# A change to a kernel

A Trainium2 kernel in Tile. Each change is traced through the code before it is run; then its result is given, and at the end why.

## The inputs

From the reference program:

~~~python
D_MODEL = 1024
BATCH = 1
SEQ = 512
DEPTH = 2
GRID_W = 64
CTX_LEN = 256
EPS = 1e-6
GDN_HEADS = 8
GDN_DK = 64
GDN_DV = 64
GDN_KEY_W = GDN_HEADS * GDN_DK
GDN_VAL_W = GDN_HEADS * GDN_DV
CONV_W = 2 * GDN_KEY_W + GDN_VAL_W
CONV_K = 5
CHUNK = 64
MLA_HEADS = 8
QK_NOPE = 64
QK_ROPE = 32
V_DIM = 64
Q_LORA = 256
KV_LORA = 128
ROPE_THETA = 10000.0
AXIS_DIM = QK_ROPE // 2
Q_BLOCK = 128
MIX_WIDTH = GDN_VAL_W + MLA_HEADS * V_DIM
FFN_HIDDEN = -(-8 * D_MODEL // (3 * 256)) * 256
IN_SPLITS = (CONV_W, GDN_VAL_W, 2 * GDN_HEADS, 2 * GDN_HEADS, Q_LORA, KV_LORA, QK_ROPE)
IN_COLS = sum(IN_SPLITS)
kernel_name = 'hybrid_gdn_mla_dit_block'
_drawn_inputs = setup_inputs
def setup_inputs(seed: int = 0) -> dict:
    key = jax.random.key(seed)
    ks = jax.random.split(key, 24)
    f32 = jnp.float32
    def nrm(k, shape, fan_in, scale=1.0):
        return jax.random.normal(k, shape, f32) * (scale * fan_in ** -0.5)
    def gain(k, shape):
        return 1.0 + 0.02 * jax.random.normal(k, shape, f32)
    dt = jnp.exp(jax.random.uniform(ks[9], (DEPTH, 2, GDN_HEADS), f32, math.log(1e-3), math.log(1e-1)))
    return {
        'x': jax.random.normal(ks[0], (BATCH, SEQ, D_MODEL), f32),
        'c': jax.random.normal(ks[1], (BATCH, D_MODEL), f32),
        'ctx': jax.random.normal(ks[2], (BATCH, CTX_LEN, D_MODEL), f32),
        'c_ctx': jax.random.normal(ks[3], (D_MODEL,), f32),
        'w_mod': nrm(ks[4], (DEPTH, D_MODEL, 6 * D_MODEL), D_MODEL, 0.5),
        'b_mod': 0.02 * jax.random.normal(ks[5], (DEPTH, 6 * D_MODEL), f32),
        'norm1_g': gain(ks[6], (DEPTH, D_MODEL)),
        'norm2_g': gain(ks[7], (DEPTH, D_MODEL)),
        'w_in': nrm(ks[8], (DEPTH, D_MODEL, IN_COLS), D_MODEL),
        'conv_w': nrm(ks[10], (DEPTH, CONV_K, CONV_W), CONV_K),
        'a_log': jnp.log(jax.random.uniform(ks[11], (DEPTH, 2, GDN_HEADS), f32, 1.0, 16.0)),
        'dt_bias': dt + jnp.log(-jnp.expm1(-dt)),
        'gdn_norm_g': gain(ks[12], (DEPTH, GDN_DV)),
        'q_norm_g': gain(ks[13], (DEPTH, Q_LORA)),
        'w_uq': nrm(ks[14], (DEPTH, Q_LORA, MLA_HEADS * (QK_NOPE + QK_ROPE)), Q_LORA),
        'kv_norm_g': gain(ks[15], (DEPTH, KV_LORA)),
        'w_ukv': nrm(ks[16], (DEPTH, KV_LORA, MLA_HEADS * (QK_NOPE + V_DIM)), KV_LORA),
        'w_out': nrm(ks[17], (DEPTH, MIX_WIDTH, D_MODEL), MIX_WIDTH),
        'w_gate': nrm(ks[18], (DEPTH, D_MODEL, FFN_HIDDEN), D_MODEL),
        'w_up': nrm(ks[19], (DEPTH, D_MODEL, FFN_HIDDEN), D_MODEL),
        'w_down': nrm(ks[20], (DEPTH, FFN_HIDDEN, D_MODEL), FFN_HIDDEN),
        'final_norm_g': gain(ks[21], (D_MODEL,)),
    }
def setup_inputs(seed=0):
    import zlib
    import numpy as np
    out = dict(_drawn_inputs(seed))
    spreads = {}
    factors = {'norm1_g': 8.0,
     'norm2_g': 6.546,
     'gdn_norm_g': 8.0,
     'q_norm_g': 8.0,
     'kv_norm_g': 8.0,
     'final_norm_g': 2.742}
    for name, (base, spread) in spreads.items():
        noise = np.random.default_rng([zlib.crc32(name.encode()), seed]).standard_normal(out[name].shape)
        drawn = base * np.exp(spread * noise) if base else spread * noise
        out[name] = __import__('jax').numpy.asarray(drawn.astype(out[name].dtype))
    for name, factor in factors.items():
        out[name] = (out[name] * factor).astype(out[name].dtype)
    return out
~~~

## The kernel

This version passes the check below. Parts that the changes do not touch are left out, as marked.

~~~python
from contextlib import ExitStack
import numpy as np
import concourse.bass as bass
import concourse.tile as tile
from concourse import mybir
from concourse._compat import with_exitstack
F32 = mybir.dt.float32
F32R = mybir.dt.float32r
AF = mybir.ActivationFunctionType
ALU = mybir.AluOpType
AX = mybir.AxisListType
PSUM = bass.MemoryType.PSUM
DRAM = bass.MemoryType.DRAM
P = 128
D = 1024
KD = 8
NC_ = 256
NL = 512
T = NC_ + NL
DEPTH = 2
HID = 2816
NH = 22
EPS = 1e-6
GRID_W = 64
GROUPS = ((0, 8), (8, 7), (15, 7))
SLOT = 776
C_ID, C_ONE, C_BLKM, C_BLK1, C_TRIF, C_TRIB, C_SEL, C_MSK = 0, 128, 256, 384, 512, 640, 768, 776
C_COS, C_SIN = 780, 780 + T
NCONST = 780 + 2 * T
B_MOD, N1, N2, CW, AL, DT, GN, QN, KN, FN = 0, 48, 56, 64, 124, 132, 140, 141, 143, 144
NSMALL = 152
@with_exitstack
def trunk_kernel(ctx, tc, xin, cc, wmod, small, win, wuq, wuk, wuv, wout, wgu, wdn, cst, out, dbg=None):
    nc = tc.nc
    V, A, G, PE = nc.vector, nc.scalar, nc.gpsimd, nc.tensor
    def pool(name, bufs=1, space=None):
        kw = {} if space is None else {"space": space}
        return ctx.enter_context(tc.tile_pool(name=name, bufs=bufs, **kw))
    cp = pool("const")
    sp = pool("slots")
    wp = pool("weights")
    mp = pool("small", 2)
    pa = pool("pa", 2, PSUM)
    pb = pool("pb", 2, PSUM)
    pc = pool("pc", 2, PSUM)
    dp = pool("dram", 1, DRAM)
    uid = [0]
    def nm(s):
        uid[0] += 1
        return f"{s}_{uid[0]}"
    BUFS = {"x": 8, "h": 16, "g": 22, "s": 4}
    def slot(tag, dt=F32, w=T):
        width = SLOT if tag != "s" else 1024
        t = sp.tile([P, width], dt, name=nm(tag), tag=tag, bufs=BUFS[tag])
        return t[:, 0:w]
    def psA():
        return pa.tile([P, 1024], F32, name=nm("psA"), tag="A")
    def psB():
        return pb.tile([P, 512], F32, name=nm("psB"), tag="B")
    def psC():
        return pc.tile([P, 512], F32, name=nm("psC"), tag="C")
    def sm(shape, tag, dt=F32, bufs=1):
        return mp.tile(shape, dt, name=nm(tag), tag=tag, bufs=bufs)
    def tt(out, a, b, op=ALU.mult, e=None):
        (e or V).tensor_tensor(out=out, in0=a, in1=b, op=op)
    def ts(out, a, s1, s2=None, op0=ALU.mult, op1=ALU.add, e=None):
        if s2 is None:
            (e or V).tensor_scalar(out=out, in0=a, scalar1=s1, scalar2=None, op0=op0)
        else:
            (e or V).tensor_scalar(out=out, in0=a, scalar1=s1, scalar2=s2, op0=op0, op1=op1)
    def stt(out, a, s, b, op0, op1):
        V.scalar_tensor_tensor(out=out, in0=a, scalar=s, in1=b, op0=op0, op1=op1)
    def act(out, a, f, **kw):
        A.activation(out, a, f, **kw)
    def cpy(out, a):
        act(out, a, AF.Copy)
    MUL, ADD, SUB = ALU.mult, ALU.add, ALU.subtract
    def dump(name, ap):
        if dbg is not None and name in dbg:
            nc.gpsimd.dma_start(out=dbg[name], in_=ap)
    cst_t = cp.tile([P, NCONST], F32, name="cst")
    nc.sync.dma_start(out=cst_t, in_=cst)
    ident = cst_t[:, C_ID:C_ID + P]
    ones_k = cst_t[:, C_ONE:C_ONE + P]
    blk_mean = cst_t[:, C_BLKM:C_BLKM + P]
    blk_one = cst_t[:, C_BLK1:C_BLK1 + P]
    tri_f = cst_t[:, C_TRIF:C_TRIF + P]
    tri_b = cst_t[:, C_TRIB:C_TRIB + P]
    sel = cst_t[:, C_SEL:C_SEL + 8]
    m0 = cst_t[:, C_MSK:C_MSK + 1]
    m1 = cst_t[:, C_MSK + 1:C_MSK + 2]
    nm0 = cst_t[:, C_MSK + 2:C_MSK + 3]
    nm1 = cst_t[:, C_MSK + 3:C_MSK + 4]
    cos_t = cst_t[:, C_COS:C_COS + T]
    sin_t = cst_t[:, C_SIN:C_SIN + T]
    ident_r = cp.tile([P, P], F32R, name="ident_r")
    cpy(ident_r, ident)
    smalls = []
    for l in range(DEPTH):
        t = cp.tile([P, NSMALL], F32, name=f"small{l}")
        nc.sync.dma_start(out=t, in_=small[l])
        smalls.append(t)
    eps_t = cp.tile([P, 4], F32, name="eps")
    G.memset(eps_t[:, 0:1], EPS)
    G.memset(eps_t[:, 1:2], 64 * 4 * EPS * EPS)
    G.memset(eps_t[:, 2:3], 4 * EPS)
    x = []
    for k in range(KD):
        t = slot("x")
        nc.sync.dma_start(out=t, in_=xin[k])
        x.append(t)
    cct = cp.tile([P, KD, 2], F32, name="cct")
    nc.sync.dma_start(out=cct, in_=cc)
    sc = cp.tile([P, KD, 32], F32, name="sc")
    G.memset(sc, 0.0)
    act(sc[:, :, 0:2], cct, AF.Silu)
    def load_raw(src, n):
        raw = wp.tile([P, 1024], F32, name=nm("wr"), tag="wr", bufs=3)
        nc.sync.dma_start(out=raw[:, 0:n], in_=src)
        return raw[:, 0:n]
    def load_w(src, n):
        raw = load_raw(src, n)
        hi = wp.tile([P, 1024], F32R, name=nm("wh"), tag="wh", bufs=2)[:, 0:n]
        lo = wp.tile([P, 1024], F32R, name=nm("wl"), tag="wl", bufs=2)[:, 0:n]
        cpy(hi, raw)
        tt(lo, raw, hi, SUB)
        return hi, lo
    def split(src, hi, lo):
        cpy(hi, src)
        tt(lo, src, hi, SUB)
    def gemm(w, xs, ps, t0, n, off=0):
        hi, lo = w
        nk = len(xs)
        for a in range(0, n, 512):
            m = min(512, n - a)
            o = ps[:, off + a:off + a + m]
            cnt = 0
            for k in range(nk):
                wk = slice(k * P, (k + 1) * P)
                for ww, xx in ((hi, xs[k][0]), (hi, xs[k][1]), (lo, xs[k][0])):
                    PE.matmul(o, ww[:, wk], xx[:, t0 + a:t0 + a + m], start=cnt == 0, stop=cnt == 3 * nk - 1)
                    cnt += 1
    def pipelined(items, load, use, depth=1):
        items = list(items)
        q = []
        for i in range(min(depth, len(items))):
            q.append(load(items[i]))
        for i, it in enumerate(items):
            if i + depth < len(items):
                q.append(load(items[i + depth]))
            use(it, q.pop(0))
    def mod_vectors(l):
        modt = sm([P, 48, 2], "mod", bufs=2)
        for g in range(3):
            ps = psB()
            for k in range(KD):
                halves = [load_raw(wmod[l, k * P:(k + 1) * P, (2 * g + i) * 1024:(2 * g + i + 1) * 1024], 1024) for i in range(2)]
                for j in range(4):
                    PE.matmul(ps[32 * j:32 * j + 32, :], sc[:, k, :], halves[j // 2][:, 512 * (j % 2):512 * (j % 2) + 512],
                              start=k == 0, stop=k == KD - 1, tile_position=(0, 32 * j))
            rows = slot("s", w=512)
            cpy(rows, ps)
            pt = psC()
            for i in range(4):
                PE.matmul(pt[:, 8 * i:8 * i + 8], rows[:, P * i:P * i + P], sel, start=True, stop=True)
            o = modt[:, 16 * g:16 * g + 16, :].rearrange("p (j i) r -> p i j r", j=4)
            b = smalls[l][:, B_MOD + 16 * g:B_MOD + 16 * g + 16].rearrange("p (j i) -> p i j", j=4)
            tt(o, pt[:, 0:32].rearrange("p (i j r) -> p i j r", i=4, j=4), b.unsqueeze(3).to_broadcast([P, 4, 4, 2]), ADD)
        al = sm([P, 2, KD, 2], "al", bufs=2)
        for i, (scale, gain) in enumerate(((8, N1), (32, N2))):
            ts(al[:, i], modt[:, scale:scale + 8, :], 1.0, op0=ADD)
            tt(al[:, i], al[:, i], smalls[l][:, gain:gain + KD].unsqueeze(2).to_broadcast([P, KD, 2]))
        return modt, al
    def rstd(src, w, scale, bias, tag="g"):
        q = slot(tag, w=w)
        l = slot(tag, w=w)
        ts(q, src, scale, bias)
        act(l, q, AF.Ln)
        act(l, l, AF.Exp, scale=-0.5)
        t = slot(tag, w=w)
        act(t, l, AF.Square)
        tt(t, q, t)
        ts(t, t, -0.5, 1.5)
        tt(l, l, t)
        return l
    def rms_stats(chunks, t0, w, scale, tag="g"):
        acc = None
        for k, c in enumerate(chunks):
            sq = slot(tag, w=w)
            act(sq, c[:, t0:t0 + w], AF.Square)
            if acc is None:
                acc = sq
            else:
                tt(acc, acc, sq, ADD)
        ps = psA()
        for a in range(0, w, 512):
            m = min(512, w - a)
            PE.matmul(ps[:, a:a + m], ones_k, acc[:, a:a + m], start=True, stop=True)
        return rstd(ps[:, 0:w], w, scale, EPS, tag)
    SEGS = ((0, NC_, 1), (NC_, NL, 0))
    def modulated(xs, al, modt, shift, t0):
        w = T - t0
        r = rms_stats(xs, t0, w, 1.0)
        hs = []
        for k in range(KD):
            t = slot("g", w=w)
            tt(t, xs[k][:, t0:], r)
            for s0, n, i in SEGS:
                if s0 >= t0:
                    ts(t[:, s0 - t0:s0 - t0 + n], t[:, s0 - t0:s0 - t0 + n], al[:, k, i:i + 1], modt[:, shift + k, i:i + 1])
            hi, lo = slot("h", F32R), slot("h", F32R)
            split(t, hi[:, t0:], lo[:, t0:])
            hs.append((hi, lo))
        return hs
    def residual(xk, ps, off, gates, k, t0):
        for s0, n, i in SEGS:
            if s0 >= t0:
                stt(xk[:, s0:s0 + n], ps[:, s0 - t0 + off:s0 - t0 + off + n], gates[:, k, i:i + 1], xk[:, s0:s0 + n], MUL, ADD)
    def tok(c):
        return 64 * c if c < 4 else 258 + 64 * (c - 4)
    def gates(l, ab):
        s = smalls[l]
        pt = psB()
        pv = pt[:, 0:192].rearrange("p (c n) -> p c n", n=16)
        for c in range(12):
            for hp in range(2):
                PE.matmul(pv[64 * hp:64 * hp + 64, c, :], ab[32 * hp:32 * hp + 32, 64 * c:64 * c + 64],
                          ident[32 * hp:32 * hp + 32, 32 * hp:32 * hp + 16], start=True, stop=True, tile_position=(32 * hp, 64 * hp))
        z = sm([P, 2, 8, 12], "gz", bufs=1)
        pr = pt[:, 0:192].rearrange("p (c k n) -> p k n c", k=2, n=8)
        tt(z[:, 0], pr[:, 0], s[:, DT:DT + 8].unsqueeze(2).to_broadcast([P, 8, 12]), ADD)
        ts(z[:, 1], pr[:, 1], -1.0)
        e = sm([P, 2, 8, 12], "ge", bufs=1)
        stt(e, z, -1.0, z, MUL, ALU.max)
        act(e, e, AF.Exp, scale=-1.0)
        r = sm([P, 2, 8, 12], "gr", bufs=1)
        ts(r, e, 2.0, op0=ADD)
        V.reciprocal(out=r, in_=r)
        tt(e, e, r)
        tt(r, e, e)
        p = sm([P, 2, 8, 12], "gp", bufs=1)
        ts(p, r, 1.0 / 17, 1.0 / 15)
        for n in (13, 11, 9, 7, 5, 3, 1):
            tt(p, p, r)
            ts(p, p, 1.0 / n, op0=ADD)
        tt(p, p, e)
        ts(z, z, 0.0, op0=ALU.max)
        stt(z, p, 2.0, z, MUL, ADD)
        ea = sm([P, 8], "gea", bufs=1)
        act(ea, s[:, AL:AL + 8], AF.Exp)
        g = sm([P, 96], "gg", bufs=1)
        stt(g.rearrange("p (a c) -> p a c", c=12), z[:, 0], -1.0, ea.unsqueeze(2).to_broadcast([P, 8, 12]), MUL, MUL)
        pg = psB()
        PE.matmul(pg[:, 0:48], tri_f, g[:, 0:48], start=True, stop=True)
        PE.matmul(pg[:, 48:96], tri_b, g[:, 48:96], start=True, stop=True)
        PE.matmul(pg[:, 96:192], blk_one, g, start=True, stop=True)
        gc = sm([P, 2, 96], "gc")
        cpy(gc.rearrange("p a b -> p (a b)"), pg[:, 0:192])
        eg = sm([P, 96], "eg")
        act(eg, gc[:, 0], AF.Exp)
        gl = sm([P, 96], "gl")
        act(gl, gc[:, 1], AF.Exp)
        ekl = sm([P, 96], "ekl")
        tt(ekl, gc[:, 1], gc[:, 0], SUB)
        tt(ekl, ekl, z[:, 1].rearrange("p a c -> p (a c)"), SUB)
        act(ekl, ekl, AF.Exp)
        gcb = sm([P, 96], "gcb")
        tt(gcb, gc[:, 0], z[:, 1].rearrange("p a c -> p (a c)"), ADD)
        pr = psB()
        PE.matmul(pr[0:96, 0:P], gc[:, 0], ident, start=True, stop=True)
        gt = sm([96, P], "gt")
        cpy(gt, pr[0:96, 0:P])
        scr = dp.tile([2, 96, 64], F32, name=nm("gscr"), tag=nm("gscr"))
        nc.gpsimd.dma_start(out=scr.rearrange("h u i -> u h i"), in_=gt.rearrange("u (h i) -> u h i", h=2))
        return dict(eg=eg, gl=gl, ekl=ekl, gcb=gcb, scr=scr)
    def conv(l, ps, chunk, t0):
        raw = slot("g", w=774)
        G.memset(raw[:, 258:260], 0.0)
        G.memset(raw[:, 772:774], 0.0)
        if t0 == 0:
            G.memset(raw[:, 0:2], 0.0)
            cpy(raw[:, 2:258], ps[:, 0:256])
        cpy(raw[:, 260:772], ps[:, 256 - t0:768 - t0])
        a0 = 0 if t0 == 0 else 258
        w = 770 - a0
        acc = slot("g", w=770)
        cw = smalls[l][:, CW + 5 * chunk:CW + 5 * chunk + 5]
        o = acc[:, a0:]
        ts(o, raw[:, a0:a0 + w], cw[:, 0:1])
        for j in range(1, 5):
            stt(o, raw[:, a0 + j:a0 + j + w], cw[:, j:j + 1], o, MUL, ADD)
        act(raw[:, a0:a0 + w], o, AF.Tanh, scale=0.5)
        stt(o, raw[:, a0:a0 + w], 1.0, o, ADD, MUL)
        return acc
    def u3(t):
        return t.rearrange("p (c i) -> p c i", i=64)
    def gdn(l, hj, kf, qf, vf, gt, c0, o_t):
        eg, gl, ekl, gcb, scr = gt["eg"], gt["gl"], gt["ekl"], gt["gcb"], gt["scr"]
        def col(t, d, n=64):
            return t[:, 48 * d + 12 * hj:48 * d + 12 * hj + 12]
        def cb(ap, n=64):
            return ap.unsqueeze(2).to_broadcast([P, ap.shape[1], n])
        gb = []
        for d in range(2):
            t = slot("g")
            u0 = 48 * d + 12 * hj
            for hp in range(2):
                src = scr[hp, u0:u0 + 12, :].rearrange("u i -> (u i)")
                nc.gpsimd.dma_start(out=t[64 * hp:64 * hp + 64, :], in_=src.partition_broadcast(64))
            gb.append(t)
        kt = slot("g")
        vs = slot("g")
        sq = slot("g")
        ssq = sm([P, 12], "ssq")
        for a, b in ((0, 8), (8, 12)):
# ... lines 316 to 322 left out
        V.tensor_reduce(out=ssq, in_=u3(sq), axis=AX.X, op=ADD)
# ... lines 324 to 327 left out
        act(rr, lw, AF.Exp, scale=-0.5)
# ... lines 329 to 391 left out
        V.transpose(out=bd[:, 384:768], in_=bt)
        L = slot("s", w=1024)
        L3 = L.rearrange("p (i j) -> p i j", j=32)
        V.transpose(out=L3, in_=bd.rearrange("p (u i) -> p i u", i=32))
        M = slot("s", w=1024)
# ... lines 397 to 407 left out
        V.transpose(out=x1.rearrange("p (u r) -> p r u", r=32), in_=M3)
        V.transpose(out=x2.rearrange("p (u s) -> p s u", s=32), in_=M.rearrange("p (r s) -> p s r", s=32))
# ... lines 410 to 444 left out
        S = None
        done = set()
        for st in range(12):
# ... lines 448 to 461 left out
            if not last:
# ... lines 463 to 467 left out
                for d in range(2):
                    o = pk[:, 64 * d:64 * d + 64]
                    if S is None:
                        cpy(S2[:, d, :], o)
                    else:
                        u = 48 * d + 12 * hj + cs[d]
                        stt(S2[:, d, :], S[:, d, :], gl[:, u:u + 1], o, MUL, ADD)
            if st * 1 >= 4 or c0 == 0:
                po = psC()
                for d in range(2):
                    c = cs[d]
                    for hp in range(2):
                        s = slice(64 * hp, 64 * hp + 64)
                        o = po[s, 64 * d:64 * d + 64]
                        if S is not None:
                            PE.matmul(o, S[s, d, :], u3(qg[d])[s, c, :], start=True, stop=False)
                        PE.matmul(o, vn[s, d, :], u3(qk[d])[s, c, :], start=S is None, stop=True)
                for d in range(2):
                    c = cs[d]
                    dst = o_t[:, 64 * c:64 * c + 64]
                    o = po[:, 64 * d:64 * d + 64]
                    if c in done:
                        tt(dst, dst, o, ADD)
                    else:
                        cpy(dst, o)
                        done.add(c)
            S = S2
    def mla(l, cq, ckv, kr, qt0, yt):
        s = smalls[l]
        r = rms_stats([ckv], 0, T, 8.0, "h")
        t = slot("h")
        stt(t, ckv, s[:, KN:KN + 1], r, MUL, MUL)
        kvh = (slot("h", F32R), slot("h", F32R))
        split(t, *kvh)
        nq = T - qt0
        r = rms_stats(cq, qt0, nq, 4.0, "h")
        cqh = []
        for k in range(2):
            t = slot("h", w=nq)
            stt(t, cq[k][:, qt0:], s[:, QN + k:QN + k + 1], r, MUL, MUL)
            hi, lo = slot("h", F32R), slot("h", F32R)
            split(t, hi[:, qt0:], lo[:, qt0:])
            cqh.append((hi, lo))
        krh = (slot("g", F32R), slot("g", F32R))
        t = slot("g")
        tt(t[0:32, :], kr[64:96, :], cos_t[64:96, :])
        t2 = slot("g")
        tt(t2[0:32, :], kr[96:128, :], sin_t[96:128, :])
        tt(t[0:32, :], t[0:32, :], t2[0:32, :], ADD)
        cpy(krh[0][0:32, :], t[0:32, :])
        tt(krh[1][0:32, :], t[0:32, :], krh[0][0:32, :], SUB)
        qrh = []
        for i in range(2):
            wa = load_w(wuq[l, 4 + i], 256)
            wb = load_w(wuq[l, 6 + i], 256)
            pA, pB = psA(), psA()
            gemm(wa, cqh, pA, qt0, nq)
            gemm(wb, cqh, pB, qt0, nq)
            t, t2 = slot("g"), slot("g")
            tt(t[:, qt0:], pA[:, 0:nq], cos_t[:, qt0:])
            tt(t2[:, qt0:], pB[:, 0:nq], sin_t[:, qt0:])
            tt(t[:, qt0:], t[:, qt0:], t2[:, qt0:], ADD)
            hl = (slot("g", F32R), slot("g", F32R))
            split(t[:, qt0:], hl[0][:, qt0:], hl[1][:, qt0:])
            qrh.append(hl)
        wv = load_w(wuv[l], 512)
        vt = []
        for i in range(6):
            pv = psB()
            lhs = kvh
            ts_ = slice(P * i, P * i + P)
            for n, (a, b) in enumerate(((lhs[0], wv[0]), (lhs[0], wv[1]), (lhs[1], wv[0]))):
                PE.matmul(pv, a[:, ts_], b, start=n == 0, stop=n == 2)
            t = slot("g", w=512)
            cpy(t, pv)
            vt.append(t)
        scale = 96.0 ** -0.5
        groups = [(NC_, NL, 6)] if qt0 else [(0, NC_, 2), (NC_, NL, 6)]
        for j in range(4):
            wq = load_w(wuq[l, j], 256)
            wk = load_w(wuk[l, j], P)
            pq, pk = psA(), psA()
            gemm(wq, cqh, pq, qt0, nq)
            gemm(wk, [kvh], pk, 0, T)
            R = []
            for hp in range(2):
                Q = (slot("g", F32R), slot("g", F32R))
                K = (slot("g", F32R), slot("g", F32R))
                nr = slice(64 * hp, 64 * hp + 64)
                rr = slice(64 - 64 * hp, 96 - 64 * hp)
                mr = slice(96 - 64 * hp, 128 - 64 * hp)
                h = 2 * j + hp
                for i in range(2):
                    nc.gpsimd.dma_start(out=Q[i][rr, qt0:], in_=qrh[h // 4][i][32 * (h % 4):32 * (h % 4) + 32, qt0:])
                    nc.gpsimd.dma_start(out=K[i][rr, :], in_=krh[i][0:32, :])
                    ts(Q[i][mr, qt0:], cos_t[mr, qt0:], 0.0)
                    ts(K[i][mr, :], cos_t[mr, :], 0.0, 1.0 - i)
                cpy(Q[0][nr, qt0:], pq[nr, 0:nq])
                tt(Q[1][nr, qt0:], pq[nr, 0:nq], Q[0][nr, qt0:], SUB)
                cpy(K[0][nr, :], pk[nr, 0:T])
                tt(K[1][nr, :], pk[nr, 0:T], K[0][nr, :], SUB)
                mx = sm([P, 6], "mx", bufs=2)
                for q0, n, nk in groups:
                    for qi in range(n // P):
                        ti = q0 // P + qi
                        ps = psA()
                        for a in range(0, nk * P, 512):
                            m = min(512, nk * P - a)
                            PE.matmul(ps[:, a:a + m], Q[0][:, P * ti:P * ti + P], K[0][:, a:a + m], start=True, stop=True)
                        V.reduce_max(out=mx[:, ti:ti + 1], in_=ps[:, 0:nk * P], axis=AX.X)
                mneg = sm([P, 6], "mneg", F32R, bufs=2)
                ts(mneg[:, qt0 // P:], mx[:, qt0 // P:], -1.0 / 32)
                pm = psA()
                for ti in range(qt0 // P, 6):
                    PE.matmul(pm[:, P * ti:P * ti + P], mneg[:, ti:ti + 1].to_broadcast([P, P]), ident_r, start=True, stop=True)
                cpy(Q[0][mr, qt0:], pm[mr, qt0:T])
                R.append((Q, K))
            ys = []
            for hp in range(2):
                Q, K = R[hp]
                h = 2 * j + hp
                py = psA()
                for q0, n, nk in groups:
                    o0 = 0 if q0 else 512
                    for i in range(nk):
                        pst = psB()
                        kr_ = slice(P * i, P * i + P)
                        for cnt, (a, b) in enumerate(((0, 0), (0, 1), (1, 0))):
                            PE.matmul(pst[:, 0:n], K[a][:, kr_], Q[b][:, q0:q0 + n], start=cnt == 0, stop=cnt == 2)
                        pt = slot("s", w=512)
                        act(pt[:, 0:n], pst[:, 0:n], AF.Exp, scale=scale)
                        vl = sm([P, P], "vl", bufs=2)
                        nr = slice(64 * hp, 64 * hp + 64)
                        orr = slice(64 - 64 * hp, 128 - 64 * hp)
                        G.memset(vl[:, orr], 1.0)
                        G.tensor_copy(vl[:, nr], vt[i][:, 64 * h:64 * h + 64])
                        PE.matmul(py[:, o0:o0 + n], vl, pt[:, 0:n], start=i == 0, stop=i == nk - 1)
                ys.append(py)
            den = slot("g")
            for hp in range(2):
                nr = slice(64 * hp, 64 * hp + 64)
                orr = slice(64 - 64 * hp, 128 - 64 * hp)
                if qt0 == 0:
                    cpy(den[nr, 0:256], ys[hp][orr, 512:768])
                cpy(den[nr, 256:], ys[hp][orr, 0:512])
            V.reciprocal(out=den[:, qt0:], in_=den[:, qt0:])
            for hp in range(2):
                nr = slice(64 * hp, 64 * hp + 64)
                if qt0 == 0:
                    tt(yt[j][nr, 0:256], ys[hp][nr, 512:768], den[nr, 0:256])
                tt(yt[j][nr, 256:], ys[hp][nr, 0:512], den[nr, 256:])
    mods = mod_vectors(0)
    for l in range(DEPTH):
        lastl = l == DEPTH - 1
        q0 = NC_ if lastl else 0
        s = smalls[l]
        modt, al = mods
        hs = modulated(x, al[:, 0], modt, 0, 0)
        if dbg is not None and l == 0:
            for k in range(KD):
                dump(f"h{k}", hs[k][0])
        xs_dram = dp.tile([KD, P, T], F32, name=nm("xscr"), tag=nm("xscr"))
        if l > 0:
            for k in range(KD):
                nc.gpsimd.dma_start(out=xs_dram[k], in_=x[k])
        o_all, z_all = [], []
        lat = {}
        def inproj_use(m, w):
            kind, hj = m
            t0 = q0 if kind in ("q", "z", "cq") else 0
            ps = psA()
            gemm(w, hs, ps, t0, T - t0)
            if kind == "tail":
                ab = slot("g")
                cpy(ab, ps[:, 0:T])
                lat["kr"] = ab
                lat["gates"] = gates(l, ab)
            elif kind in "kqv":
                ch = {"q": 0, "k": 4, "v": 8}[kind] + hj
                lat[kind] = conv(l, ps, ch, t0)
            elif kind == "z":
                zt, th = slot("g"), slot("g")
                w_ = T - t0
                act(th[:, t0:], ps[:, 0:w_], AF.Tanh, scale=0.5)
                stt(zt[:, t0:], th[:, t0:], 1.0, ps[:, 0:w_], ADD, MUL)
                o_t = slot("x")
                gdn(l, hj, lat["k"], lat["q"], lat["v"], lat["gates"], q0 // 64, o_t)
                sq, sq2 = slot("g"), slot("g")
                act(sq[:, t0:], o_t[:, t0:], AF.Square)
                if t0 == 0:
                    act(sq2[:, 0:256], lat["q"][:, 0:256], AF.Square)
                act(sq2[:, 256:], lat["q"][:, 258:770], AF.Square)
                stt(sq[:, t0:], sq2[:, t0:], 64 * 64 * EPS, sq[:, t0:], MUL, ADD)
                ps2 = psA()
                for a in range(0, w_, 512):
                    n = min(512, w_ - a)
                    PE.matmul(ps2[:, a:a + n], blk_mean, sq[:, t0 + a:t0 + a + n], start=True, stop=True)
                r = rstd(ps2[:, 0:w_], w_, 1.0, 256 * EPS * EPS)
                gh = sm([P, 1], "gh")
                ts(gh, s[:, GN:GN + 1], 0.5)
                stt(o_t[:, t0:], o_t[:, t0:], gh, r, MUL, MUL)
                tt(o_t[:, t0:], o_t[:, t0:], zt[:, t0:])
                o_all.append(o_t)
            elif kind == "ckv":
                t = slot("g")
                cpy(t, ps[:, 0:T])
                lat["ckv"] = t
            elif kind == "cq":
                t = slot("g")
                cpy(t[:, t0:], ps[:, 0:T - t0])
                lat.setdefault("cq", []).append(t)
        chunks = [("tail", 0)]
        for hj in range(4):
            chunks += [("k", hj), ("q", hj), ("v", hj), ("z", hj)]
        chunks += [("ckv", 0), ("cq", 0), ("cq", 1)]
        order = {c: i for i, c in enumerate(chunks)}
        pipelined(chunks, lambda m: load_w(win[l, order[m]], 1024), inproj_use)
        if dbg is not None and l == 0:
            for j in range(4):
                dump(f"og{j}", o_all[j])
        yt = [slot("x") for _ in range(4)]
        mla(l, lat["cq"], lat["ckv"], lat["kr"], q0, yt)
        if dbg is not None and l == 0:
            for j in range(4):
                dump(f"ym{j}", yt[j])
        ys = []
        for t in o_all + yt:
            hi, lo = slot("h", F32R), slot("h", F32R)
            split(t[:, q0:], hi[:, q0:], lo[:, q0:])
            ys.append((hi, lo))
        x = []
        for k in range(KD):
            t = slot("x")
            nc.sync.dma_start(out=t[:, q0:], in_=(xin if l == 0 else xs_dram)[k][:, q0:])
            x.append(t)
        def outproj_use(m, w):
            ps = psA()
            gemm(w, ys, ps, q0, T - q0)
            residual(x[m], ps, 0, modt[:, 16:24, :], m, q0)
        pipelined(range(KD), lambda m: load_w(wout[l, m], 1024), outproj_use)
        if dbg is not None and l == 0:
            for k in range(KD):
                dump(f"x{k}", x[k])
        if not lastl:
            mods = mod_vectors(l + 1)
        h2 = modulated(x, al[:, 1], modt, 24, q0)
        w_ = T - q0
        items = []
        for g, (f0, nf) in enumerate(GROUPS):
            items += [("gu", f0 + f, 0) for f in range(nf)]
            items += [("dn", m, g) for m in range(KD)]
        hid = []
        def ffn_load(it):
            kind, m, g = it
            if kind == "gu":
                return load_w(wgu[l, m, 0], 1024), load_w(wgu[l, m, 1], 1024)
            f0, nf = GROUPS[g]
            return load_w(wdn[l, m][:, f0 * P:(f0 + nf) * P], nf * P)
        def ffn_use(it, w):
            kind, m, g = it
            if kind == "gu":
                if any(m == f0 for f0, _ in GROUPS):
                    hid.clear()
                pg, pu = psA(), psA()
                gemm(w[0], h2, pg, q0, w_)
                gemm(w[1], h2, pu, q0, w_)
                t = slot("s", w=w_)
                act(t, pg[:, 0:w_], AF.Silu)
                tt(t, t, pu[:, 0:w_])
                hi, lo = slot("g", F32R), slot("g", F32R)
                split(t, hi[:, q0:], lo[:, q0:])
                hid.append((hi, lo))
            else:
                ps = psA()
                gemm(w, list(hid), ps, q0, w_)
                residual(x[m], ps, 0, modt[:, 40:48, :], m, q0)
        pipelined(items, ffn_load, ffn_use)
        if dbg is not None and l == 0:
            for k in range(KD):
                dump(f"xf{k}", x[k])
    r = rms_stats(x, NC_, NL, 1.0)
    for k in range(KD):
        t = slot("g", w=NL)
        stt(t, x[k][:, NC_:], smalls[0][:, FN + k:FN + k + 1], r, MUL, MUL)
        nc.sync.dma_start(out=out[k], in_=t)
def _columns():
    perm = []
    for a in range(2):
        perm += [16 * a + (i + 8) % 16 for i in range(16)]
    z0, a0, b0, q0, c0, r0 = 1536, 2048, 2064, 2080, 2336, 2464
    tail = []
    for hp in range(2):
        for base in (a0, b0):
            for d in range(2):
                tail += [base + 8 * d + 2 * j + hp for j in range(4)]
        tail += [-1] * 16
    tail += [r0 + i for i in range(32)] + [r0 + p for p in perm]
    cols = list(tail)
    for j in range(4):
        for base in (512, 0, 1024, z0):
            cols += list(range(base + P * j, base + P * j + P))
    cols += list(range(c0, c0 + P)) + list(range(q0, q0 + 2 * P))
    uq = []
    for h in range(8):
# ... lines 772 to 779 left out
def _constants():
# ... lines 781 to 785 left out
    same = (p[:, None] // 64) == (p[None, :] // 64)
# ... lines 787 to 808 left out
    c[:, C_COS:C_COS + T] = np.tile(cos, (4, 1))
    c[:, C_SIN:C_SIN + T] = np.tile(sin, (4, 1))
    return c
def _tiles(w, n):
    w = np.asarray(w)
    l, k = w.shape[0], w.shape[1]
    return np.ascontiguousarray(w.reshape(l, k // P, P, n, P).transpose(0, 3, 2, 1, 4).reshape(l, n, P, k))
# ... lines 816 to 823 left out
    win = np.concatenate([i["w_in"], np.zeros((DEPTH, D, 1), np.float32)], axis=2)[:, :, cols]
    o["win"] = _tiles(win, 20)
# ... lines 826 to 831 left out
    def col(a, n):
        return a.reshape(DEPTH, n, P).transpose(0, 2, 1)
    def heads(a):
        a = a.reshape(DEPTH, 2, 4, 2).transpose(0, 3, 1, 2).reshape(DEPTH, 2, 1, 8)
        return np.broadcast_to(a, (DEPTH, 2, 64, 8)).reshape(DEPTH, P, 8)
# ... lines 837 to 844 left out
_INS = ["xin", "cc", "wmod", "small", "win", "wuq", "wuk", "wuv", "wout", "wgu", "wdn", "cst"]
def kernel(**inputs):
    import concourse.bacc as bacc
    from concourse.bass_utils import run_bass_kernel_spmd
    nc = bacc.Bacc("TRN2", target_bir_lowering=False, num_devices=1)
    arrays = _layout(inputs)
    args = [nc.dram_tensor(n, arrays[n].shape, mybir.dt.from_np(arrays[n].dtype), kind="ExternalInput").ap() for n in _INS]
    out = nc.dram_tensor("out_0", (KD, P, NL), F32, kind="ExternalOutput").ap()
    with tile.TileContext(nc) as tc:
        trunk_kernel(tc, *args, out)
    r = run_bass_kernel_spmd(nc, [{n: arrays[n] for n in _INS}], core_ids=[0])
    return np.ascontiguousarray(r.results[0]["out_0"].reshape(D, NL).T)[None]
~~~

## The check

Each version is built for the chip and then run in the instruction-level simulator with its race detector on. The run must end, and the outputs must be finite and agree with the reference within bounds. A version can fail by a data race, a semaphore race, a deadlock, NaN or inf, wrong values, a read of memory that it has not written, or a refusal by the build. The simulator fills memory that was never written with NaN and refuses most reads of bytes that still belong to an earlier tile. Tile gives a tile its slot at its first write; tiles of one tag take their slots in the order in which the code first writes them, while other ready work may be reordered; a deadlock over slots is found when the kernel is built. The race detector takes semaphore waits and drains, with what follows from them, as order. Queue order serves between TensorE's matmuls and transposes, except in the row-tile case below; on another engine it does not order a compute instruction's write after an earlier compute instruction's read, whatever the distance. It also counts as data races, when nothing orders them, two engines on one PSUM bank and 32-partition quadrant, reads included; two matmuls from different row tiles of one tiling mode into one bank and quadrant; and two Pool instructions in which different Q7 cores both read or both write the same 16 partitions, the cores being counted from each operand's start partition. A wait on an engine's compute instruction covers its earlier compute instructions. Most reads of SBUF or PSUM bytes last written under another tensor's name are refused, padding included.

## Change 1, to the kernel above

~~~diff
--- before.py
+++ after.py
@@ -48,7 +48,7 @@
     def nm(s):
         uid[0] += 1
         return f"{s}_{uid[0]}"
-    BUFS = {"x": 8, "h": 16, "g": 22, "s": 4}
+    BUFS = {"x": 10, "h": 16, "g": 18, "s": 4, "r": 2}
     def slot(tag, dt=F32, w=T):
         width = SLOT if tag != "s" else 1024
         t = sp.tile([P, width], dt, name=nm(tag), tag=tag, bufs=BUFS[tag])
@@ -78,8 +78,10 @@
     def dump(name, ap):
         if dbg is not None and name in dbg:
             nc.gpsimd.dma_start(out=dbg[name], in_=ap)
+    cct = cp.tile([P, KD, 2], F32, name="cct")
+    nc.sync.dma_start(out=cct, in_=cc)
     cst_t = cp.tile([P, NCONST], F32, name="cst")
-    nc.sync.dma_start(out=cst_t, in_=cst)
+    nc.sync.dma_start(out=cst_t[:, 0:C_COS], in_=cst[:, 0:C_COS])
     ident = cst_t[:, C_ID:C_ID + P]
     ones_k = cst_t[:, C_ONE:C_ONE + P]
     blk_mean = cst_t[:, C_BLKM:C_BLKM + P]
@@ -104,13 +106,6 @@
     G.memset(eps_t[:, 0:1], EPS)
     G.memset(eps_t[:, 1:2], 64 * 4 * EPS * EPS)
     G.memset(eps_t[:, 2:3], 4 * EPS)
-    x = []
-    for k in range(KD):
-        t = slot("x")
-        nc.sync.dma_start(out=t, in_=xin[k])
-        x.append(t)
-    cct = cp.tile([P, KD, 2], F32, name="cct")
-    nc.sync.dma_start(out=cct, in_=cc)
     sc = cp.tile([P, KD, 32], F32, name="sc")
     G.memset(sc, 0.0)
     act(sc[:, :, 0:2], cct, AF.Silu)
@@ -149,28 +144,39 @@
             if i + depth < len(items):
                 q.append(load(items[i + depth]))
             use(it, q.pop(0))
-    def mod_vectors(l):
-        modt = sm([P, 48, 2], "mod", bufs=2)
-        for g in range(3):
-            ps = psB()
-            for k in range(KD):
-                halves = [load_raw(wmod[l, k * P:(k + 1) * P, (2 * g + i) * 1024:(2 * g + i + 1) * 1024], 1024) for i in range(2)]
-                for j in range(4):
-                    PE.matmul(ps[32 * j:32 * j + 32, :], sc[:, k, :], halves[j // 2][:, 512 * (j % 2):512 * (j % 2) + 512],
-                              start=k == 0, stop=k == KD - 1, tile_position=(0, 32 * j))
-            rows = slot("s", w=512)
+    class Mod:
+        def __init__(self, l):
+            self.l = l
+            self.t = sm([P, 48, 2], "mod", bufs=2)
+            self.al = sm([P, 2, KD, 2], "al", bufs=2)
+            self.units = [(g, k) for g in range(3) for k in range(KD)]
+            self.ps = None
+        def tick(self, n=1):
+            for _ in range(min(n, len(self.units))):
+                self.unit(*self.units.pop(0))
+        def unit(self, g, k):
+            l = self.l
+            if k == 0:
+                self.ps = psB()
+            ps = self.ps
+            halves = [load_raw(wmod[l, k * P:(k + 1) * P, (2 * g + i) * 1024:(2 * g + i + 1) * 1024], 1024) for i in range(2)]
+            for j in range(4):
+                PE.matmul(ps[32 * j:32 * j + 32, :], sc[:, k, :], halves[j // 2][:, 512 * (j % 2):512 * (j % 2) + 512],
+                          start=k == 0, stop=k == KD - 1, tile_position=(0, 32 * j))
+            if k < KD - 1:
+                return
+            rows = slot("r", w=512)
             cpy(rows, ps)
-            pt = psC()
+            pt = psB()
             for i in range(4):
                 PE.matmul(pt[:, 8 * i:8 * i + 8], rows[:, P * i:P * i + P], sel, start=True, stop=True)
-            o = modt[:, 16 * g:16 * g + 16, :].rearrange("p (j i) r -> p i j r", j=4)
+            o = self.t[:, 16 * g:16 * g + 16, :].rearrange("p (j i) r -> p i j r", j=4)
             b = smalls[l][:, B_MOD + 16 * g:B_MOD + 16 * g + 16].rearrange("p (j i) -> p i j", j=4)
             tt(o, pt[:, 0:32].rearrange("p (i j r) -> p i j r", i=4, j=4), b.unsqueeze(3).to_broadcast([P, 4, 4, 2]), ADD)
-        al = sm([P, 2, KD, 2], "al", bufs=2)
-        for i, (scale, gain) in enumerate(((8, N1), (32, N2))):
-            ts(al[:, i], modt[:, scale:scale + 8, :], 1.0, op0=ADD)
-            tt(al[:, i], al[:, i], smalls[l][:, gain:gain + KD].unsqueeze(2).to_broadcast([P, KD, 2]))
-        return modt, al
+            for i, gg, scale, gain in ((0, 0, 8, N1), (1, 2, 32, N2)):
+                if gg == g:
+                    ts(self.al[:, i], self.t[:, scale:scale + 8, :], 1.0, op0=ADD)
+                    tt(self.al[:, i], self.al[:, i], smalls[l][:, gain:gain + KD].unsqueeze(2).to_broadcast([P, KD, 2]))
     def rstd(src, w, scale, bias, tag="g"):
         q = slot(tag, w=w)
         l = slot(tag, w=w)
@@ -274,7 +280,7 @@
         nc.gpsimd.dma_start(out=scr.rearrange("h u i -> u h i"), in_=gt.rearrange("u (h i) -> u h i", h=2))
         return dict(eg=eg, gl=gl, ekl=ekl, gcb=gcb, scr=scr)
     def conv(l, ps, chunk, t0):
-        raw = slot("g", w=774)
+        raw = slot("r", w=774)
         G.memset(raw[:, 258:260], 0.0)
         G.memset(raw[:, 772:774], 0.0)
         if t0 == 0:
@@ -283,7 +289,7 @@
         cpy(raw[:, 260:772], ps[:, 256 - t0:768 - t0])
         a0 = 0 if t0 == 0 else 258
         w = 770 - a0
-        acc = slot("g", w=770)
+        acc = slot("x", w=770)
         cw = smalls[l][:, CW + 5 * chunk:CW + 5 * chunk + 5]
         o = acc[:, a0:]
         ts(o, raw[:, a0:a0 + w], cw[:, 0:1])
@@ -492,6 +498,22 @@
                         cpy(dst, o)
                         done.add(c)
             S = S2
+        t0 = 64 * c0
+        w_ = T - t0
+        sq, sq2 = slot("g"), slot("g")
+        act(sq[:, t0:], o_t[:, t0:], AF.Square)
+        if t0 == 0:
+            act(sq2[:, 0:256], qf[:, 0:256], AF.Square)
+        act(sq2[:, 256:], qf[:, 258:770], AF.Square)
+        stt(sq[:, t0:], sq2[:, t0:], 64 * 64 * EPS, sq[:, t0:], MUL, ADD)
+        ps2 = psA()
+        for a in range(0, w_, 512):
+            n = min(512, w_ - a)
+            PE.matmul(ps2[:, a:a + n], blk_mean, sq[:, t0 + a:t0 + a + n], start=True, stop=True)
+        r = rstd(ps2[:, 0:w_], w_, 1.0, 256 * EPS * EPS)
+        gh = sm([P, 1], "gh")
+        ts(gh, smalls[l][:, GN:GN + 1], 0.5)
+        stt(o_t[:, t0:], o_t[:, t0:], gh, r, MUL, MUL)
     def mla(l, cq, ckv, kr, qt0, yt):
         s = smalls[l]
         r = rms_stats([ckv], 0, T, 8.0, "h")
@@ -582,13 +604,14 @@
                     PE.matmul(pm[:, P * ti:P * ti + P], mneg[:, ti:ti + 1].to_broadcast([P, P]), ident_r, start=True, stop=True)
                 cpy(Q[0][mr, qt0:], pm[mr, qt0:T])
                 R.append((Q, K))
-            ys = []
             for hp in range(2):
                 Q, K = R[hp]
                 h = 2 * j + hp
-                py = psA()
+                pys = {}
                 for q0, n, nk in groups:
-                    o0 = 0 if q0 else 512
+                    o0 = 0
+                    py = psC()
+                    pys[q0] = py
                     for i in range(nk):
                         pst = psB()
                         kr_ = slice(P * i, P * i + P)
@@ -602,26 +625,25 @@
                         G.memset(vl[:, orr], 1.0)
                         G.tensor_copy(vl[:, nr], vt[i][:, 64 * h:64 * h + 64])
                         PE.matmul(py[:, o0:o0 + n], vl, pt[:, 0:n], start=i == 0, stop=i == nk - 1)
-                ys.append(py)
-            den = slot("g")
-            for hp in range(2):
                 nr = slice(64 * hp, 64 * hp + 64)
                 orr = slice(64 - 64 * hp, 128 - 64 * hp)
-                if qt0 == 0:
-                    cpy(den[nr, 0:256], ys[hp][orr, 512:768])
-                cpy(den[nr, 256:], ys[hp][orr, 0:512])
-            V.reciprocal(out=den[:, qt0:], in_=den[:, qt0:])
-            for hp in range(2):
-                nr = slice(64 * hp, 64 * hp + 64)
-                if qt0 == 0:
-                    tt(yt[j][nr, 0:256], ys[hp][nr, 512:768], den[nr, 0:256])
-                tt(yt[j][nr, 256:], ys[hp][nr, 0:512], den[nr, 256:])
-    mods = mod_vectors(0)
+                den = slot("g")
+                for q0, n, nk in groups:
+                    V.reciprocal(out=den[nr, q0:q0 + n], in_=pys[q0][orr, 0:n])
+                    tt(yt[j][nr, q0:q0 + n], pys[q0][nr, 0:n], den[nr, q0:q0 + n])
+    mod = Mod(0)
+    x = []
+    for k in range(KD):
+        mod.tick()
+        t = slot("x")
+        nc.sync.dma_start(out=t, in_=xin[k])
+        x.append(t)
+    nc.sync.dma_start(out=cst_t[:, C_COS:], in_=cst[:, C_COS:])
     for l in range(DEPTH):
         lastl = l == DEPTH - 1
         q0 = NC_ if lastl else 0
         s = smalls[l]
-        modt, al = mods
+        modt, al = mod.t, mod.al
         hs = modulated(x, al[:, 0], modt, 0, 0)
         if dbg is not None and l == 0:
             for k in range(KD):
@@ -632,48 +654,39 @@
                 nc.gpsimd.dma_start(out=xs_dram[k], in_=x[k])
         o_all, z_all = [], []
         lat = {}
+        for hj in range(4):
+            o_t = slot("x")
+            G.memset(o_t[:, 0:1], 0.0)
+            o_all.append(o_t)
         def inproj_use(m, w):
             kind, hj = m
             t0 = q0 if kind in ("q", "z", "cq") else 0
+            if l == 0 and kind != "tail":
+                mod.tick()
             ps = psA()
             gemm(w, hs, ps, t0, T - t0)
             if kind == "tail":
-                ab = slot("g")
+                ab = slot("x")
                 cpy(ab, ps[:, 0:T])
                 lat["kr"] = ab
                 lat["gates"] = gates(l, ab)
             elif kind in "kqv":
                 ch = {"q": 0, "k": 4, "v": 8}[kind] + hj
                 lat[kind] = conv(l, ps, ch, t0)
+                if kind == "v":
+                    gdn(l, hj, lat["k"], lat["q"], lat["v"], lat["gates"], q0 // 64, o_all[hj])
             elif kind == "z":
-                zt, th = slot("g"), slot("g")
-                w_ = T - t0
-                act(th[:, t0:], ps[:, 0:w_], AF.Tanh, scale=0.5)
-                stt(zt[:, t0:], th[:, t0:], 1.0, ps[:, 0:w_], ADD, MUL)
-                o_t = slot("x")
-                gdn(l, hj, lat["k"], lat["q"], lat["v"], lat["gates"], q0 // 64, o_t)
-                sq, sq2 = slot("g"), slot("g")
-                act(sq[:, t0:], o_t[:, t0:], AF.Square)
-                if t0 == 0:
-                    act(sq2[:, 0:256], lat["q"][:, 0:256], AF.Square)
-                act(sq2[:, 256:], lat["q"][:, 258:770], AF.Square)
-                stt(sq[:, t0:], sq2[:, t0:], 64 * 64 * EPS, sq[:, t0:], MUL, ADD)
-                ps2 = psA()
-                for a in range(0, w_, 512):
-                    n = min(512, w_ - a)
-                    PE.matmul(ps2[:, a:a + n], blk_mean, sq[:, t0 + a:t0 + a + n], start=True, stop=True)
-                r = rstd(ps2[:, 0:w_], w_, 1.0, 256 * EPS * EPS)
-                gh = sm([P, 1], "gh")
-                ts(gh, s[:, GN:GN + 1], 0.5)
-                stt(o_t[:, t0:], o_t[:, t0:], gh, r, MUL, MUL)
-                tt(o_t[:, t0:], o_t[:, t0:], zt[:, t0:])
-                o_all.append(o_t)
+                o_t = o_all[hj]
+                th = slot("r")
+                act(th[:, t0:], ps[:, 0:T - t0], AF.Tanh, scale=0.5)
+                stt(th[:, t0:], th[:, t0:], 1.0, ps[:, 0:T - t0], ADD, MUL)
+                tt(o_t[:, t0:], o_t[:, t0:], th[:, t0:])
             elif kind == "ckv":
-                t = slot("g")
+                t = slot("x")
                 cpy(t, ps[:, 0:T])
                 lat["ckv"] = t
             elif kind == "cq":
-                t = slot("g")
+                t = slot("x")
                 cpy(t[:, t0:], ps[:, 0:T - t0])
                 lat.setdefault("cq", []).append(t)
         chunks = [("tail", 0)]
@@ -681,7 +694,8 @@
             chunks += [("k", hj), ("q", hj), ("v", hj), ("z", hj)]
         chunks += [("ckv", 0), ("cq", 0), ("cq", 1)]
         order = {c: i for i, c in enumerate(chunks)}
-        pipelined(chunks, lambda m: load_w(win[l, order[m]], 1024), inproj_use)
+        todo = [c for c in chunks if c[0] != "z"] + [("z", j) for j in range(4)]
+        pipelined(todo, lambda m: load_w(win[l, order[m]], 1024), inproj_use)
         if dbg is not None and l == 0:
             for j in range(4):
                 dump(f"og{j}", o_all[j])
@@ -708,8 +722,7 @@
         if dbg is not None and l == 0:
             for k in range(KD):
                 dump(f"x{k}", x[k])
-        if not lastl:
-            mods = mod_vectors(l + 1)
+        nmod = None if lastl else Mod(l + 1)
         h2 = modulated(x, al[:, 1], modt, 24, q0)
         w_ = T - q0
         items = []
@@ -725,6 +738,8 @@
             return load_w(wdn[l, m][:, f0 * P:(f0 + nf) * P], nf * P)
         def ffn_use(it, w):
             kind, m, g = it
+            if nmod is not None:
+                nmod.tick()
             if kind == "gu":
                 if any(m == f0 for f0, _ in GROUPS):
                     hid.clear()
@@ -742,6 +757,7 @@
                 gemm(w, list(hid), ps, q0, w_)
                 residual(x[m], ps, 0, modt[:, 40:48, :], m, q0)
         pipelined(items, ffn_load, ffn_use)
+        mod = nmod
         if dbg is not None and l == 0:
             for k in range(KD):
                 dump(f"xf{k}", x[k])
~~~

### Trace

1. The hunks, in order.
- BUFS: x 8→10, g 22→18, new tag r with 2.
- The `cct` load moves first; the `cst_t` load shrinks to columns 0:780.
- The x loads leave the preamble.
- `mod_vectors` becomes `Mod`: 24 units (g, k); `rows` moves to tag r, `pt` from tag C to B.
- `conv`: `raw` to tag r, `acc` to tag x.
- The output norm moves to the end of `gdn`.
- `mla`: `py` becomes one psC tile per group; reciprocal reads PSUM.
- Startup: 8 ticks interleaved with x loads, then the cos/sin columns.
- `o_t` tiles taken up front with a Pool memset; `ab`, `ckv`, `cq` to tag x; `gdn` runs at "v"; z chunks go last; ticks in the in-projection and the FFN.

2. SBUF: x, g and r all have width 776; 8+22 = 30 slots before, 10+18+2 = 30 after. No growth. PSUM pools are unchanged.

3. Constants. Columns 780 on are loaded after the x loop, under the same name `cst_t`; their first printed readers are in `mla`. Both DMAs precede those readers in trace order. Closed.

4. Are the modulation vectors written before use? The 8 startup ticks run (0,0)..(0,7), writing `self.t[:, 0:16]` and `al[:, 0]` (scale 8:16). `modulated(x, al[:, 0], modt, 0, 0)` reads exactly those. Layer 0 has 19 non-tail items, 16 units remain, so g=1 and g=2 finish before `modt[:, 16:24]` and `al[:, 1]` (32:40) are read. The FFN has 22+24 = 46 items, enough for 24 units of `Mod(1)`. Tags mod and al have bufs=2 for two objects. No gap.

5. Tag x (10 slots), layer 0 in-projection. The eight x tiles are last read in `modulated`, since they are reloaded from `xin` or `xs_dram`. Then: o0..o3 (4), `ab` (5, held to `mla`), k0, q0, v0 (8). `qf` is now read at the end of `gdn`. k1, q1 take 9 and 10; v1 waits for a tile of head pair 0, whose readers in `gdn(0)` come earlier in the code. After v3: ckv, cq0, cq1 beside o×4 and ab make 8 once k3, q3, v3 are released. That fits.

6. Tag x in `mla`. The four `yt` tiles get slots at first write. ab, ckv, cq are last read at the top of `mla`, before `yt[0]` is written: o×4 + yt×4 = 8. The reloaded x tiles take two free slots, then wait on the splits of `o_all + yt`, which need h slots released by `hs` and `mla`, all earlier. In layer 1 the memsets of o2, o3 wait on x releases (`modulated` and the `xs_dram` stores, traced earlier on the same Pool queue). No cycle.

7. Tag r (2 slots): `raw` lives inside `conv`, `rows` between a copy and four matmuls, `th` inside one z item. At most one is needed at a time in code order. `slot("r", w=774)` fits 776.

8. Tag B (2 slots) is the new long hold. `todo` = tail, k0, q0, v0, k1, q1, v1, k2, q2, v2, k3, q3, v3, ckv, cq0, cq1, z0..z3. Tick 1 (k0) opens `ps` of g=1; tick 8 (q2) closes it. So one B slot is held across `gdn(0)` (after tick 3) and `gdn(1)` (after tick 6). Tick 9 (v2) opens g=2, held across `gdn(2)` and `gdn(3)` until tick 16 (z0). Each `gdn` of layer 0 therefore has one B slot. Question: does `gdn` hold two psB tiles at once? The allocations of `pk` and its neighbours are in the omitted lines 316 to 467. The printed part of the scan uses `po = psC()`, and the added tail uses psA. `gates` runs at the tail item, before tick 1; its psB tiles are sequential. The printed lines give no cycle; the risk stays open on unseen lines.

9. Closing a unit: `pt = psB()` is first written after `cpy(rows, ps)`, the last reader of `ps`. It needs any one B slot. In the FFN nothing else uses B. Tile gives the held tile its own bank, so no other `start=True` clears its written-bits; the four column tiles write separate quadrants.

10. Tag wr (3 slots). In code order: load of item i+1, two halves for the tick, then the gemm. The raw tile of item i+1 is released by its `cpy(hi)` and `tt(lo)`, which need wh/wl slots (2 each). In-projection: item i holds one, item i−1 has released the other, so the release does not depend on gemm i. Fine.

11. The FFN case is tighter. A "gu" item holds both wh slots. With item i and i+1 both "gu": raws a', b' of item i+1 take two wr slots, and their splits wait for wh slots freed by the gemms of item i. The tick of item i is traced before those gemms and needs two raws, with one wr slot free. Half 0 loads, matmuls j=0,1 read `halves[0]` only and release it; half 1 takes that slot, matmuls j=2,3 follow; then the gemms of item i run. Those need only item i's weights, split earlier. First trip: a0, b0 are split at once, a1 and b1 hold two slots, the third cycles. The halves of unit 7 behave alike. The cycle does not close.

12. Tag g (18 slots) in `mla`. Long-lived: krh 2, qrh 4, vt 6 = 12; kr, cq, ckv no longer count. Per j: Q, K for hp=0 take 4 (16), for hp=1 another 4 (20). That exceeds 18 in code order. Does it close a cycle? Before the change the need was 12+8+1 = 21 of 22, the inputs being released by then.

13. Following it. In code order, hp=1 writes Q[0], K[0] (17, 18), then Q[1] needs slot 19. A release must come from hp=0's Q/K, whose last readers are the second loop's matmuls for hp=0, traced later. Other ready work may be reordered, so can that loop run first? It needs `pst` (B, free), `pt` (s), `vl`, `py` (C, two tiles for two groups). None is tag g. Its score matmuls finish and release Q, K of hp=0 without `den`, which is written later, in order after hp=1's tiles. `pq`, `pk` hold both A slots, though.

14. Tag A decides. `pq, pk = psA(), psA()` stay live until hp=1's `tt(Q[1][nr, qt0:], pq...)` and `tt(K[1][nr, :], pk...)`. hp=0's max pass needs `ps = psA()` and `pm = psA()`, a third A tile, so it waits for `pq` or `pk` to be released, which needs hp=1's Q[1] or K[1] written. First writes of g go in order Q0[0], K0[0], Q0[1], K0[1] (16), Q1[0], K1[0] (18), Q1[1] (19). No slot is left for Q1[1] or K1[1], so neither `pq` nor `pk` is released. hp=0's second loop reads `Q[0]` after `cpy(Q[0][mr, qt0:], pm...)`, which needs an A slot. Could krh, qrh or vt free a slot at j=0? All are read again for later j. The cycle closes: g waits on hp=0's scores, those wait on A, A waits on g. With 22 slots the 20 fitted.

15. Remaining operands. The reciprocal reads PSUM partitions `orr` and writes SBUF `nr`, 64-partition halves, one PSUM input; an operand refusal would also stop the build, and the Trainium skill gives no rule against it. `tt(yt...)` has one PSUM input. The g demand of `gdn` against 18 lies in omitted lines.

16. Weighing. The slot cycle of step 14 arises at j=0 of the first `mla` on every schedule and is found at build. Steps 8 and 15 leave open only earlier cycles of the same class. The version is expected to fail as a deadlock.

Verdict before the run: it deadlocks (chance of passing: 6 in 100).

### Result

The version deadlocked.

~~~text
DeadlockException: Deadlock detected!
Tile vl_814_5377 (needed by I-5378, InstMemset from kernel.py::625) is waiting for a slot of tag 'vl' of pool 'small' (bufs=2); all of that tag's slots are held by vl_807_5356, vl_810_5366.
Tile gh_1937_13222 (needed by I-13223, InstTensorScalarPtr from kernel.py::68) is waiting for a slot of tag 'gh' of pool 'small' (bufs=1); all of that tag's slots are held by gh_1807_12295.
Tile wh_947_5829 (needed by I-5831, InstActivation from kernel.py::74) is waiting for a slot of tag 'wh' of pool 'weights' (bufs=2); all of that tag's slots are held by wh_859_5525, wh_862_5531.
Tile psA_783_5268 (needed by I-5269, InstMatmult from kernel.py::598) is waiting for a slot of tag 'A' of pool 'pa' (bufs=2); all of that tag's slots are held by psA_776_5231, psA_777_5232.
Tile g_792_5301 (needed by I-5310, InstTensorScalarPtr from kernel.py::68) is waiting for a slot of tag 'g' of pool 'slots' (bufs=18); all of that tag's slots are held by g_727_5074, g_728_5075, g_741_5126, g_742_5127, g_753_5173, g_754_5174, g_759_5187, g_761_5193, g_763_5199, g_765_5205, g_767_5211, g_769_5217, g_778_5251, g_779_5252, g_780_5253, g_781_5254, g_791_5300, g_793_5302.
Tile wr_1037_6137 (needed by I-6138, InstDMACopy from kernel.py::114) is waiting for a slot of tag 'wr' of pool 'weights' (bufs=3); all of that tag's slots are held by wr_1034_6131, wr_946_5827, wr_949_5833.
If the tiles on a line above must be live at the same time, raise bufs= for their tag or give some of them another tag.
  line 869, in kernel: with tile.TileContext(nc) as tc:
~~~

## Trying a fix

Step 14 found this cycle. `g_792` is Q[1] of hp=1, waiting on 18 full g slots; `psA_783` waits on `psA_776` and `psA_777`, which are `pq` and `pk`. The setting line is BUFS, g 22→18. Two long-lived g tiles can go; h has room for `krh`.

~~~diff
--- before.py
+++ after.py
@@ -531,5 +531,5 @@
             split(t, hi[:, qt0:], lo[:, qt0:])
             cqh.append((hi, lo))
-        krh = (slot("g", F32R), slot("g", F32R))
+        krh = (slot("h", F32R), slot("h", F32R))
         t = slot("g")
         tt(t[0:32, :], kr[64:96, :], cos_t[64:96, :])
~~~

Tag g then holds qrh 4, vt 6 and eight Q/K tiles, exactly 18, so hp=1 can split `pq` and `pk` and release tag A; `den` comes after hp=0's tiles are free. Tag h holds kvh 2, cqh 4 and krh 2 of 16, beside short transients, and all leave before `ys` needs sixteen. SBUF does not grow. The risk is the zero margin in g and a fault hidden later, in the FFN or layer 1. Chance of passing: 86 in 100.

The patched version passed the check.

The run confirms that the build no longer deadlocks and that the outputs agree with the reference; the patched version was not run on a chip. It does not test the hunks one by one. The patch removes the cycle and takes back no part of the change. It leaves no spare g slot at the peak in `mla`; moving `vt` at `t = slot("g", w=512)` to h instead of `krh` would leave four by the same count.

## Why change 1 failed

The deciding rule comes from the code and the message: tiles that must be live together cannot outnumber the `bufs` of their tag, even where other ready work may be reordered. Before the change, 22 slots covered the 20 tiles, so hp=1's splits could run ahead and free `pq` and `pk` for hp=0's waiting max pass.

On a chip. The build stops while the instructions are being ordered, so no program exists and nothing reaches a chip.

The trace in hindsight. Step 14 decided it. Step 12 is false in "the need was 12+8+1 = 21": the original first writes `den` after hp=0's matmuls have freed its four `Q` and `K` tiles, so the need was 20. Step 16 is false in "only earlier cycles of the same class": step 15 also left an operand refusal open.

Steps 8 and 15 rested on left-out `gdn` lines. The message shows no wait on tag B, and a layer 1 tile holding the single gh slot means that layer 0's norm at the end of `gdn` had let it go. The patched version keeps `gdn`, the PSUM-source reciprocal and the FFN ticks of step 11 as changed, so none of them stops the build. The trace named no second fault, and the run showed none.

To carry over. When a change lowers a tag's `bufs` or gives the tag more tiles, count that tag's tiles that are live together in code order in each function that uses it, including functions whose allocations of that tag the diff hardly touches. Where the count exceeds the slots, test whether the releasing readers wait on the write that lacks a slot, directly or through another full tag, such as two PSUM tiles held across both halves of a loop.
